# A change to a kernel

A Trainium2 kernel in raw Bass. Each change is traced through the code before it is run; then its result is given, and at the end why.

## The inputs

From the reference program:

~~~python
D_MODEL = 1024
BATCH = 1
SEQ = 1024
DEPTH = 1
N_MIXERS = 3
NORM_EPS = 1e-6
POOL_WINDOWS = (2, 4, 8, 16)
POOL_GROUPS = len(POOL_WINDOWS)
POOL_CH = D_MODEL // POOL_GROUPS
SCONV_WIDTH = 3
SSM_EXPAND = 2
SSM_D_INNER = SSM_EXPAND * D_MODEL
SSM_HEAD_DIM = 64
SSM_HEADS = SSM_D_INNER // SSM_HEAD_DIM
SSM_GROUPS = 4
SSM_STATE = 128
SSM_CONV_WIDTH = 4
SSM_CHUNK = 128
SSM_CONV_DIM = SSM_D_INNER + 2 * SSM_GROUPS * SSM_STATE
SSM_IN_DIM = SSM_D_INNER + SSM_CONV_DIM + SSM_HEADS
MOE_GROUPS = 4
MOE_EXPERTS_PER_GROUP = 8
MOE_EXPERTS = MOE_GROUPS * MOE_EXPERTS_PER_GROUP
MOE_TOP_K = 2
MOE_D_FF = 512
MOE_BLOCK = 128
N_POOL_LAYERS = len(range(0, DEPTH, N_MIXERS))
N_SCONV_LAYERS = len(range(1, DEPTH, N_MIXERS))
N_SSM_LAYERS = len(range(2, DEPTH, N_MIXERS))
kernel_name = "hybrid_pool_conv_ssd_hmoe"
_drawn_inputs = setup_inputs
def setup_inputs(seed: int = 0) -> dict:
    key = jax.random.key(seed)
    ks = jax.random.split(key, 24)
    f32 = jnp.float32
    d = D_MODEL
    def nrm(k, shape, fan_in):
        return jax.random.normal(k, shape, f32) * (fan_in ** -0.5)
    def gain(k, shape):
        return 1.0 + 0.05 * jax.random.normal(k, shape, f32)
    dt0 = jnp.exp(jax.random.uniform(ks[13], (N_SSM_LAYERS, SSM_HEADS), f32)
                  * (np.log(0.1) - np.log(0.001)) + np.log(0.001))
    dt_bias = dt0 + jnp.log(-jnp.expm1(-dt0))
    a_log = jnp.log(jax.random.uniform(ks[14], (N_SSM_LAYERS, SSM_HEADS), f32, 1.0, 16.0))
    return {
        "x": jax.random.normal(ks[0], (BATCH, SEQ, d), f32),
        "norm_mix": gain(ks[1], (DEPTH, d)),
        "norm_ffn": gain(ks[2], (DEPTH, d)),
        "norm_final": gain(ks[3], (d,)),
        "pool_w": nrm(ks[4], (N_POOL_LAYERS, POOL_GROUPS, POOL_CH, POOL_CH), POOL_CH),
        "pool_scale": gain(ks[5], (N_POOL_LAYERS, d)),
        "sconv_in_w": nrm(ks[6], (N_SCONV_LAYERS, d, 3 * d), d),
        "sconv_taps": nrm(ks[7], (N_SCONV_LAYERS, SCONV_WIDTH, d), SCONV_WIDTH),
        "sconv_out_w": nrm(ks[8], (N_SCONV_LAYERS, d, d), d),
        "ssm_in_w": nrm(ks[9], (N_SSM_LAYERS, d, SSM_IN_DIM), d),
        "ssm_conv_w": nrm(ks[10], (N_SSM_LAYERS, SSM_CONV_WIDTH, SSM_CONV_DIM), SSM_CONV_WIDTH),
        "ssm_conv_b": 0.01 * jax.random.normal(ks[11], (N_SSM_LAYERS, SSM_CONV_DIM), f32),
        "ssm_dt_bias": dt_bias,
        "ssm_a_log": a_log,
        "ssm_d": gain(ks[12], (N_SSM_LAYERS, SSM_HEADS)),
        "ssm_norm_w": gain(ks[15], (N_SSM_LAYERS, SSM_D_INNER)),
        "ssm_out_w": nrm(ks[16], (N_SSM_LAYERS, SSM_D_INNER, d), SSM_D_INNER),
        "router_group_w": nrm(ks[17], (DEPTH, d, MOE_GROUPS), d),
        "router_group_b": 0.01 * jax.random.normal(ks[18], (DEPTH, MOE_GROUPS), f32),
        "router_expert_w": nrm(ks[19], (DEPTH, d, MOE_EXPERTS), d),
        "router_expert_b": 0.01 * jax.random.normal(ks[20], (DEPTH, MOE_EXPERTS), f32),
        "expert_w_gu": nrm(ks[21], (DEPTH, MOE_EXPERTS, d, 2 * MOE_D_FF), d),
        "expert_w_down": nrm(ks[22], (DEPTH, MOE_EXPERTS, MOE_D_FF, d), MOE_D_FF),
    }
def setup_inputs(seed=0):
    import zlib
    import numpy as np
    out = dict(_drawn_inputs(seed))
    spreads = {}
    factors = {'router_group_b': 3.305, 'router_expert_b': 4.576}
    for name, (base, spread) in spreads.items():
        noise = np.random.default_rng([zlib.crc32(name.encode()), seed]).standard_normal(out[name].shape)
        drawn = base * np.exp(spread * noise) if base else spread * noise
        out[name] = __import__('jax').numpy.asarray(drawn.astype(out[name].dtype))
    for name, factor in factors.items():
        out[name] = (out[name] * factor).astype(out[name].dtype)
    return out
~~~

## The kernel

This version passes the check below. Parts that the changes do not touch are left out, as marked.

~~~python
from contextlib import ExitStack
import numpy as np
import concourse.bass as bass
from concourse import mybir
def hybrid_pool_moe(nc, x, norm_mix, norm_ffn, norm_final, pool_w, pool_scale,
                    w_rg, b_rg, w_re, b_re, w_gu, w_down, out):
    f32, f32r, bf16, f16 = mybir.dt.float32, mybir.dt.float32r, mybir.dt.bfloat16, mybir.dt.float16
    i32, u32 = mybir.dt.int32, mybir.dt.uint32
    ALU, ACT, AX = mybir.AluOpType, mybir.ActivationFunctionType, mybir.AxisListType.X
    P = 128
    TOKENS, D = x.shape[1], x.shape[2]
    TILES = TOKENS // P
    EPS = 1e-6
    WINDOWS = (2, 4, 8, 16)
    HALO = WINDOWS[-1]
    NG = w_rg.shape[2]
    E = w_re.shape[2]
    NJ = E // NG
    NL = NG + E
    K = 2
    F = w_down.shape[2]
    KD, KF = D // P, F // P
    N = 512
    OVERFLOW, MORE = K * TOKENS // P + 2, TOKENS // P - 1
    BLOCKS = E + OVERFLOW + 1
    PAIR = 2 * D
    PER_STEP = (KD + KF) // 2
    GU_PAIRS = KD // 2
    RAW, SPLIT, XG = 18, 3, 3
    FLIGHT = 4
    H = P // 2
    FIRST_SMALL, LAST_SMALL, EVERY = 5, 27, 2
    SMALLS = (LAST_SMALL - FIRST_SMALL) // EVERY + 1
    HEAD = 4
    RANKED = E - HEAD - 3
    LATE, IN_BANKS = 3, 2
    FREE_STEP = HEAD
    GIVEN = {HEAD: 2}
    LEAN = 18
    SPARE = sum(GIVEN.values())
# ... lines 41 to 44 left out
    normed = nc.dram_tensor("normed", [TOKENS, D], f32).ap()
    total = nc.dram_tensor("total", [TOKENS, D], f32).ap()
    ctx = ExitStack()
    with ctx:
        def sem(name):
            return ctx.enter_context(nc.semaphore(name))
        KB = 1024
        ARENA = 204 * KB
        base = (nc.sbuf_base + 31) // 32 * 32
        ctx.enter_context(nc.sbuf_tensor("arena", [P, ARENA // 4], f32))
        def at(name, shape, dt, offset):
            return nc.alloc_sbuf_tensor_at(name, shape, dt, offset=base + offset)
        def small(name, shape, dt):
            return ctx.enter_context(nc.sbuf_tensor(name, shape, dt))
        SLOT = 4 * PAIR
        raw = [at(f"raw{q}", [P, PAIR], f32, q * SLOT) for q in range(RAW)]
        w_lo = [at(f"w_lo{q}", [P, PAIR], f32r, q * SLOT) for q in range(RAW)]
        HI = RAW * SLOT
        WORK = HI + SPLIT * SLOT
        NFIN = WORK + 32 * KB
        w_hi = at("w_hi", [P, SPLIT, PAIR], f32r, HI)
        nfin = at("nfin", [P, D], f32, NFIN)
        lower = at("lower", [P, D], f32, NFIN)
        MIX_SLOT = RAW - 3
        RES_SLOT = MIX_SLOT - TILES // 2
        RW_SLOT = RES_SLOT - 3
        MIX, RES, RW = MIX_SLOT * SLOT, RES_SLOT * SLOT, RW_SLOT * SLOT
        res = at("res", [P, TILES, D], f32, RES)
        xg = at("xg", [P, XG, D], f32, WORK)
        x_hi = at("x_hi", [P, KD, P], f32r, WORK + 12 * KB)
        x_lo = at("x_lo", [P, KD, P], f32r, WORK + 16 * KB)
        silu = at("silu", [P, F], f32, WORK + 20 * KB)
        hid = at("hid", [P, F], f32, WORK + 22 * KB)
        h_hi = at("h_hi", [P, KF, P], f32r, WORK + 24 * KB)
        h_lo = at("h_lo", [P, KF, P], f32r, WORK + 26 * KB)
        ysb = at("ysb", [P, D], f32, WORK + 28 * KB)
        kept_y = [at(f"kept_y{k}", [P, D], f32, WORK + (12 + 4 * k) * KB) for k in range(IN_BANKS)]
        MAIN = E * PER_STEP
        FIRST = FREE_STEP * PER_STEP - (PER_STEP - GU_PAIRS)
        raw_of, hi_of, raw_free, hi_free, raw_loads = [], [], [], [], []
        in_raw, in_hi, loads = [-1] * RAW, [-1] * SPLIT, [0] * RAW
        for m in range(MAIN):
            for _ in range(next((n for s, n in GIVEN.items() if m == s * PER_STEP - (PER_STEP - GU_PAIRS)), 0)):
                in_hi.append(in_raw.pop())
            r, h = (in_raw.index(min(in_raw)), in_hi.index(min(in_hi))) if m >= FIRST else (m % RAW, m % SPLIT)
            raw_of.append(r)
            hi_of.append(h)
            raw_free.append(in_raw[r] + 1)
            hi_free.append(in_hi[h] + 1)
            loads[r] += 1
            raw_loads.append(16 * loads[r])
            in_raw[r], in_hi[h] = m, m
        end_raw = sorted(range(RAW - SPARE), key=lambda r: in_raw[r])[:TILES // 2 + 1]
        end_free = [in_raw[r] + 1 for r in end_raw]
        END_H = end_raw[TILES // 2]
        h2_hi = at("h2_hi", [P, KF, P], f32r, END_H * SLOT)
        h2_lo = at("h2_lo", [P, KF, P], f32r, END_H * SLOT + 2 * KB)
        end_junk = at("end_junk", [P, D], bf16, END_H * SLOT + 4 * KB)
        XS = 3
        xs = [at(f"xs{n}", [P, XS, D], bf16, HI + n * XS * 2 * KB) for n in range(3)]
        x_rest = at("x_rest", [P, D], f32, HI + 3 * XS * 2 * KB)
        pw_hi = at("pw_hi", [P, KD, 2 * P], f32r, MIX)
        pw_lo = at("pw_lo", [P, KD, 2 * P], f32r, MIX + 8 * KB)
# ... lines 108 to 131 left out
        def room(first, last):
            cursor[0], cursor[1] = first, last
        def tmp(name, shape, dt=f32):
            size = int(np.prod(shape)) * (2 if dt in (bf16, f16) else 4)
            here = cursor[0]
            cursor[0] += (size + 31) // 32 * 32
            assert cursor[0] <= cursor[1], name
            return at(name, [P] + list(shape), dt, here)
        KT = K * TILES
# ... lines 141 to 183 left out
        BINS = OVERFLOW + 1
        PAD = E // 2
# ... lines 186 to 227 left out
        psum = ctx.enter_context(nc.psum_tensor("psum", [P, 8, N], f32))
        bank = lambda b, n=1: psum[:, b:b + n, :].rearrange("p b n -> p (b n)")
        PT, PY, NXT, LG, MISC, SLOTS = bank(0, 2), bank(2, 2), bank(4, 2), bank(6), bank(7), bank(0)
        GU, Y, XT, HT = bank(0, 2), bank(2, 2), bank(4, 2), bank(6)
        OVER_Y, OVER_HT = bank(6, 2), bank(4)
        OVER_SLOTS, OVER_GATES = bank(4), bank(5)
        BOTH_T = MISC[0:2 * E, 2 * E:2 * E + P]
        BOTH_POS = MISC[:, 6 * E:8 * E]
        BOTH_SMALL = MISC[0:H, 8 * E:8 * E + 2 * SMALLS].rearrange("p (n c) -> p n c", n=2)
        ORDER, PLACES = (HT[:, n * E:(n + 1) * E] for n in range(2))
# ... lines 238 to 305 left out
        raw_in = [sem(f"raw_in{i}") for i in range(RAW)]
        hi_done = sem("hi_done")
        lo_done = sem("lo_done")
        pair_used = sem("pair_used")
# ... lines 310 to 334 left out
        def expert(s):
            swapped = {0: E - 1, E - 1: 0, 3 * NJ - 1: E - LATE, E - LATE: 3 * NJ - 1}
            return swapped.get(s, s) if isinstance(s, int) else s
        def is_small(s0):
            return FIRST_SMALL <= s0 <= LAST_SMALL and (s0 - FIRST_SMALL) % EVERY == 0
        def small_turn(q0, turn):
            return turn + (q0 - FIRST_SMALL) // EVERY
        def pair(s, j):
            if isinstance(s, int) and s == 0:
                return j
            if isinstance(s, int) and s == E:
                return PER_STEP * E - (PER_STEP - GU_PAIRS) + (j - GU_PAIRS)
            return s * PER_STEP + (j - (PER_STEP - GU_PAIRS))
        def raw_at(s0, j):
            return raw_of[pair(s0, j)]
        def hi_at(s0, j):
            h = hi_of[pair(s0, j)]
            return w_hi[:, h, :] if h < SPLIT else w_lo[RAW - 1 - (h - SPLIT)][:]
        def start(s):
            return s * PER_STEP - (PER_STEP - GU_PAIRS)
        def lead(s):
            return 2 if s < LEAN else 1
        def pw_low(eng, h):
            half = slice(h * KD // 2, (h + 1) * KD // 2)
            eng.tensor_tensor(pw_lo[:, half, :], pw[:, half, :], pw_hi[:, half, :].bitcast(f32),
                              ALU.subtract).then_inc(pw_split, 1)
        def bc(ap, axis, shape):
            return ap.unsqueeze(axis).to_broadcast(shape)
        def by_k(ap):
            return ap.rearrange("p (k i) -> p k i", k=K)
        def landed(q, turn):
            return raw_loads[q]
        def parts(s0):
            return [j for j in range(PER_STEP) if (j < GU_PAIRS or s0 > 0) and (j >= GU_PAIRS or s0 < E)]
        def main_steps(step):
            for s in range(E + 1):
                step(s, s, 0)
        def h_split_at(s0):
            return GU_PAIRS if s0 == 1 else 2
        def place(m):
            s, j = next((s, j) for s in range(FREE_STEP, E + 1) for j in parts(s) if pair(s, j) == m)
            return s, s, j
        def up_to(following, one, s, n):
            while following[0] < min(start(s) + n, MAIN):
                one(*place(following[0]))
                following[0] += 1
        def late_tile(k):
            return xg[:, (E - LATE + k) % XG, :]
        def end_tile(i):
            return raw[end_raw[i // 2]][:, (i % 2) * D:(i % 2 + 1) * D]
        @block.sync
        def _(sp):
            def load_x(i):
                sp.dma_start(res[:, i, :], x_rows[i * P:(i + 1) * P, :]).then_inc(x_in[i], 16)
# ... lines 389 to 394 left out
            sp.dma_start(nf_all[:], norm_ffn.to_broadcast([P, D])).then_inc(nf_in, 16)
            sp.dma_start(nf_cols[:], norm_ffn.rearrange("a (p k) -> (a p) k", k=KD)).then_inc(router_w_in, 16)
            sp.dma_start(wr_g[:], w_rg[0].rearrange("(p k) e -> p (k e)", k=KD)).then_inc(router_w_in, 16)
            sp.dma_start(wr_e[:], w_re[0].rearrange("(p k) e -> p (k e)", k=KD)).then_inc(router_w_in, 16)
            for i in range(3, TILES):
                load_x(i)
            sp.dma_start(bias[:, 0:NG], b_rg.to_broadcast([P, NG])).then_inc(bias_in, 16)
            sp.dma_start(bias[:, NG:NL], b_re.to_broadcast([P, E])).then_inc(bias_in, 16)
            def load(s, s0, j, e):
                q = raw_at(s0, j)
                src = gu_rows if j < GU_PAIRS else dn_rows
                c = j if j < GU_PAIRS else j - GU_PAIRS
                sp.dma_start(raw[q][:], src[bass.ds(e, 1), :, c * PAIR:(c + 1) * PAIR]
                             .rearrange("a p n -> (a p) n")).then_inc(raw_in[q], 16)
            def expert_of(s):
                if isinstance(s, int) and not HEAD <= s < HEAD + RANKED:
                    return expert(s)
                where = slice(s, s + 1) if isinstance(s, int) else bass.ds(s, 1)
                return sp.value_load(order[0:1, where], min_val=0, max_val=E - 1)
            def step(s, s0, turn):
                if s0 == HEAD:
                    sp.wait_ge(order_made, 1)
                e_up = expert_of(s) if s0 < E else None
                e_down = expert_of(s - 1) if s0 > 0 else None
                for j in parts(s0):
                    if isinstance(s, int) and pair(s, j) == RW_SLOT:
                        sp.wait_ge(pw_split, 2)
                    if isinstance(s, int) and RES_SLOT <= pair(s, j) < MIX_SLOT:
                        for i in (2 * (pair(s, j) - RES_SLOT), 2 * (pair(s, j) - RES_SLOT) + 1):
                            sp.wait_ge(res_made, i + 1)
                            sp.dma_start(total[i * P:(i + 1) * P, :], res[:, i, :])\
                                .then_inc(res_stored, 16)
                        sp.wait_ge(nx_made, i + 1)
                        sp.wait_ge(nx_turned, i + 1)
                        sp.wait_ge(res_stored, 16 * (i + 1))
                    if isinstance(s, int) and pair(s, j) == MIX_SLOT:
                        sp.wait_ge(mixed, TILES)
                        for g in range(XG - 1):
                            sp.wait_ge(gathered[g], 16)
                    if isinstance(s, int) and s >= FREE_STEP:
                        sp.wait_ge(pair_used, raw_free[pair(s, j)])
                    elif not (isinstance(s, int) and pair(s, j) < RAW):
                        sp.wait_ge(pair_used, pair(s, j) - RAW + 1)
                    before = pair(s0, j) - FLIGHT
                    if before >= 0:
                        sp.wait_ge(raw_in[raw_of[before]], landed(before, turn))
                    load(s, s0, j, e_up if j < GU_PAIRS else e_down)
            main_steps(step)
            sp.wait_ge(hid_made, LAST_SMALL + 1)
            sp.dma_start(nfin[:], norm_final.rearrange("(a d) -> a d", a=1).to_broadcast([P, D]))\
                .then_inc(nfin_in, 16)
            sp.wait_ge(over_made, 1)
            n = sp.value_load(n_over[0:1, 0:1], min_val=0, max_val=OVERFLOW)
            def finish(turn):
                for i in range(TILES):
                    sp.wait_ge(pair_used, end_free[i // 2])
                    sp.dma_start(end_tile(i), total[i * P:(i + 1) * P, :]).then_inc(y_in[i], 16)
                for i in range(TILES):
                    sp.wait_ge(out_made, turn * TILES + i + 1)
                    sp.dma_start(out_rows[i * P:(i + 1) * P, :], end_tile(i)).then_inc(out_stored, 16)
            sp.wait_ge(y_stored, 16 * (E - LATE))
            finish(0)
            with sp.If(n):
                sp.wait_ge(out_stored, 16 * TILES)
                sp.wait_ge(late_stored, 16 * LATE)
                sp.wait_ge(over_listed, 1)
                sp.wait_ge(pair_used, MAIN)
                with sp.Fori(0, n) as v:
                    e = sp.value_load(over_e[0:1, bass.ds(v, 1)], min_val=0, max_val=E - 1)
                    for j in range(PER_STEP):
                        sp.wait_ge(pair_used, v * PER_STEP + (MAIN - PER_STEP + j + 1))
                        src = gu_rows if j < GU_PAIRS else dn_rows
                        c = j if j < GU_PAIRS else j - GU_PAIRS
                        sp.dma_start(raw[j][:], src[bass.ds(e, 1), :, c * PAIR:(c + 1) * PAIR]
                                     .rearrange("a p n -> (a p) n")).then_inc(raw_in[j], 16)
                sp.wait_ge(y_stored, n * 16 + 16 * E)
                sp.wait_ge(pair_used, n * PER_STEP + MAIN)
                finish(1)
                sp.wait_ge(out_stored, 2 * 16 * TILES)
# ... lines 474 to 476 left out
        def _(pool):
            chain = [0]
            def link(ins):
                chain[0] += 1
                ins.then_inc(consts, 1)
                pool.wait_ge(consts, chain[0])
# ... lines 483 to 508 left out
            nc.gpsimd.affine_select(out=tri[:], in_=tri[:], compare_op=ALU.is_gt, fill=0.0,
                                    base=0, pattern=[[1, P]], channel_multiplier=-1)
            def slot_ranks(where):
                nc.gpsimd.iota(where, [[1, 4], [4, 8], [32, 2], [H, 2]], base=0, channel_multiplier=0,
                               allow_small_or_imprecise_dtypes=True)
            def tokens(where):
                return nc.gpsimd.iota(where, [[0, K], [P, TILES]], base=-TOKENS, channel_multiplier=1,
                                      allow_small_or_imprecise_dtypes=True)
# ... lines 517 to 524 left out
            STATIC = 1 << 16
# ... lines 526 to 544 left out
            def store(i):
                pool.wait_ge(nx_made, i + 1)
                pool.dma_start(normed[i * P:(i + 1) * P, :], nx[:, i % 2, :])\
                    .then_inc(nx_stored[i % 2], 16)
# ... lines 549 to 552 left out
            def last_row(s, more):
                return TOKENS - 1 if isinstance(s, int) else pool.snap((s | (more * TOKENS - 1)) & (TOKENS - 1))
            def column(s):
                return slice(s, s + 1) if isinstance(s, int) else bass.ds(s, 1)
            def gather_rows(g, rows, most, slots=P):
                pool.indirect_dma_start(
                    out=xg[0:slots, g, :], out_offset=None, in_=normed[:, :],
                    in_offset=bass.IndirectOffsetOnAxis(ap=rows[0:slots].bitcast(u32), axis=0),
                    bounds_check=most, oob_is_err=False).then_inc(gathered[g], 16)
            def gather(s, g, copies, rows):
                nc.gpsimd.tensor_copy(src_now[:, g:g + 1], rows).then_inc(idx_now, 1)
                pool.wait_ge(idx_now, copies)
                gather_rows(g, src_now[:, g:g + 1], last_row(s, 1))
            def scatter_rows(rows, most, slots=P):
                pool.indirect_dma_start(
                    out=total[:, :], out_offset=bass.IndirectOffsetOnAxis(ap=rows[0:slots].bitcast(u32), axis=0),
                    in_=ysb[0:slots, :], in_offset=None, bounds_check=most, oob_is_err=False,
                    compute_op=ALU.add).then_inc(y_stored, 16)
            def put(col, copies):
                nc.gpsimd.tensor_copy(gate_now[:], gate_all[:, col]).then_inc(gate_put, 1)
                nc.gpsimd.tensor_copy(dst_now[:], src_all[:, col]).then_inc(idx_now, 1)
                pool.wait_ge(idx_now, copies)
            def first_scatter():
                pool.wait_ge(gates_made, 1)
                put(column(expert(0)), 2)
                pool.wait_ge(res_stored, 16 * TILES)
                pool.wait_ge(y_copied, 1)
                scatter_rows(dst_now[:], TOKENS - 1)
            def scatter(s):
                pool.wait_ge(y_stored, s * 16)
                pool.wait_ge(y_copied, s + 1)
                scatter_rows(src_all[:, column(s)], TOKENS - 1, H if is_small(s) else P)
            def further_scatter(s, copies):
                pool.wait_ge(y_stored, s * 16)
                put(column(s), copies)
                pool.wait_ge(y_copied, s - 1)
                scatter_rows(dst_now[:], last_row(s, 2))
            pool.wait_ge(tables_made, 1)
            for s in range(XG):
                gather_rows(s, src_all[:, column(expert(s))], TOKENS - 1)
            def step(s, s0, turn):
                if s == 1:
                    first_scatter()
                    pool.wait_ge(pos_made, 1)
                if s < E - XG:
                    pool.wait_ge(x_turned, s + 1)
                    if s == 0:
                        gather(XG, 0, 1, src_all[:, column(expert(XG))])
                    else:
                        gather_rows(s % XG, src_all[:, column(s + XG)], TOKENS - 1, H if is_small(s + XG) else P)
                if 1 < s <= E - LATE:
                    scatter(s - 1)
# ... lines 605 to 607 left out
            def late_rows(k):
                return bass.IndirectOffsetOnAxis(ap=src_all[:, column(E - LATE + k)].bitcast(u32), axis=0)
# ... lines 610 to 620 left out
            with pool.If(n):
                pool.wait_ge(late_stored, 16 * LATE)
                pool.wait_ge(pair_used, MAIN)
                pool.wait_ge(y_copied, E - IN_BANKS)
                for k, kept in enumerate((ysb[:], kept_y[0][:], kept_y[1][:])):
# ... lines 626 to 645 left out
        def _(act):
            chain = [0]
            def sum_squares(where, rows, i, sums):
                chain[0] += 1
                nc.scalar.activation(where, rows, ACT.Square, accum_out=sums[:, i:i + 1])\
                    .then_inc(act_step, 1)
            def root(i, sums, roots):
                act.wait_ge(act_step, chain[0])
                return nc.scalar.activation(roots[:, i:i + 1], sums[:, i:i + 1], ACT.Sqrt,
                                            scale=1.0 / D, bias=eps[:])
            def root_mean_square(where, rows, i, sums, roots):
                sum_squares(where, rows, i, sums)
                return root(i, sums, roots)
            def square(i):
                act.wait_ge(x_in[i], 16)
                root_mean_square(junk[:], res[:, i, :], i, ss, rs).then_inc(squares, 1)
            def split_x(i):
                act.wait_ge(scales, i + 1)
                if i >= XS:
                    act.wait_ge(pooled, i - XS + 2)
                nc.scalar.activation(xs[0][:, i % XS, :], res[:, i, :], ACT.Identity,
                                     scale=rs[:, i:i + 1]).then_inc(xs_first, 1)
            def split_rest(i):
                act.wait_ge(rest_made, i + 1)
                nc.scalar.activation(xs[1][:, i % XS, :], x_rest[:], ACT.Copy).then_inc(xs_second, 1)
            def split_pooled(i):
                act.wait_ge(pooled, i + 1)
                if i >= 2:
                    act.wait_ge(mixed, i - 1)
                nc.scalar.activation(pt_hi[i % 2][:].rearrange("p k t -> p (k t)"), PT, ACT.Copy)\
                    .then_inc(pt_hi_done, 1)
            def square_2(i):
                act.wait_ge(res_made, i + 1)
                root_mean_square(junk[:], res[:, i, :], i, ss2, rs2).then_inc(squares2, 1)
            def copy_turned(i):
                act.wait_ge(nx_turned, i + 1)
                if i >= 2:
                    act.wait_ge(logits_done, i - 1)
                nc.scalar.activation(nxT[:, i % 2, :, :].rearrange("p k t -> p (k t)"), NXT, ACT.Copy)\
                    .then_inc(nxT_copied, 1)
            def router_exps():
                act.wait_ge(g_shift, 1)
                nc.scalar.activation(gexp[:], g_below[:], ACT.Exp).then_inc(g_exp, 1)
                act.wait_ge(e_shift, 1)
                nc.scalar.activation(t8[3][:], t8[2][:], ACT.Exp).then_inc(e_exp, 1)
                nc.scalar.activation(warm[:, 1:2], eps[:], ACT.Silu)
            def split_pair(s, s0, j, turn=0):
                q = raw_at(s0, j)
                act.wait_ge(raw_in[q], landed(pair(s0, j), turn))
                if isinstance(s, int) and s >= FREE_STEP:
                    act.wait_ge(pair_used, hi_free[pair(s, j)])
                elif not (isinstance(s, int) and pair(s, j) < SPLIT):
                    act.wait_ge(pair_used, pair(s, j) - SPLIT + 1)
                nc.scalar.activation(hi_at(s0, j), raw[q][:], ACT.Copy).then_inc(hi_done, 1)
            act.wait_ge(consts, 1)
            nc.scalar.activation(root_of_eps[:], eps[:], ACT.Sqrt)
            square(0)
            split_x(0)
            split_rest(0)
            def split_pool_w(h):
                act.wait_ge(pw_made, h + 1)
                half = slice(h * KD // 2, (h + 1) * KD // 2)
                nc.scalar.activation(pw_hi[:, half, :], pw[:, half, :], ACT.Copy).then_inc(pw_hi_done, 1)
            split_pool_w(0)
            square(1)
            split_pool_w(1)
# ... lines 712 to 736 left out
            def split_x_block(s, few=False):
                act.wait_ge(x_turned, s + 1)
                if few:
                    nc.scalar.activation(x_hi[:, :, 0:H], XT.rearrange("p (k t) -> p k t", k=KD)[:, :, 0:H],
                                         ACT.Copy).then_inc(x_hi_done, 1)
                else:
                    nc.scalar.activation(x_hi[:].rearrange("p k t -> p (k t)"), XT, ACT.Copy)\
                        .then_inc(x_hi_done, 1)
            def copy_lower(s, gu_end):
                act.wait_ge(pair_used, gu_end)
                act.wait_ge(hid_made, s)
                nc.scalar.activation(lower[0:H, :], GU[H:P, :], ACT.Copy).then_inc(lower_copied, 1)
            def split_first_x():
                for h, (turned, split) in enumerate(((half_x_turned, half_x_hi_done), (x_turned, x_hi_done))):
                    half = slice(h * KD // 2, (h + 1) * KD // 2)
                    act.wait_ge(turned, 1)
                    nc.scalar.activation(x0_hi[:, half, :].rearrange("p k t -> p (k t)"),
                                         XT[:, h * N:(h + 1) * N], ACT.Copy).then_inc(split, 1)
            def silu_block(s, gu_end, gu=GU):
                act.wait_ge(pair_used, gu_end)
                if not (isinstance(s, int) and s == 0):
                    act.wait_ge(hid_made, s)
                nc.scalar.activation(silu[:], gu[:, 0:F], ACT.Silu).then_inc(silu_done, 1)
            def silu_of_sums(s, turn):
                act.wait_ge(summed, turn + 1)
                act.wait_ge(hid_made, s)
                nc.scalar.activation(silu[0:H, :], lower[0:H, 0:F], ACT.Silu).then_inc(silu_done, 1)
            def split_h_block(s, dn_end, turned=HT, hi=h_hi):
                act.wait_ge(hid_turned, s + 1)
                if dn_end is not None:
                    act.wait_ge(pair_used, dn_end)
                nc.scalar.activation(hi[:].rearrange("p k t -> p (k t)"), turned, ACT.Copy)\
                    .then_inc(h_hi_done, 1)
            def copy_y(gates, dn_end, stored, y=Y):
                act.wait_ge(pair_used, dn_end)
                if stored is not None:
                    act.wait_ge(y_stored, stored * 16)
                nc.scalar.activation(ysb[:], y, ACT.Identity, scale=gates).then_inc(y_copied, 1)
            def gates_of_y(s):
                if s == 0:
                    act.wait_ge(gate_put, 1)
                if s == 1:
                    act.wait_ge(pos_made, 1)
            def early_step(s):
                for j in parts(s):
# ... lines 782 to 797 left out
                    if s == 0 and j == GU_PAIRS - 1:
# ... lines 799 to 802 left out
                        for m in (2, 3):
                            split_pair(1, 1, m)
            def step(s, s0, turn):
                if s < FREE_STEP:
                    early_step(s)
# ... lines 808 to 826 left out
                if s == E - 1:
                    act.wait_ge(pair_used, start(s))
                    act.wait_ge(y_stored, 16 * (E - LATE))
                    col = E - LATE
                    nc.scalar.activation(ysb[:], Y, ACT.Identity, scale=gate_all[:, col:col + 1])\
                        .then_inc(y_copied, 1)
            def final_square(i, turn):
                act.wait_ge(y_in[i], 16 * (turn + 1))
                root_mean_square(end_junk[:], end_tile(i), i, ss, rs).then_inc(squares3, 1)
            split_next = [FIRST]
# ... lines 837 to 839 left out
            def late_squares(k):
                act.wait_ge(late_sum, k + 1)
                root_mean_square(end_junk[:], late_tile(k), k, ss2, rs2).then_inc(late_square, 1)
# ... lines 843 to 849 left out
            with act.If(n):
                act.wait_ge(pair_used, MAIN)
                for k, y in enumerate((Y, GU)):
                    kept = kept_y[k][:]
                    col = E - IN_BANKS + k
                    nc.scalar.activation(kept, y, ACT.Identity, scale=gate_all[:, col:col + 1]).then_inc(late_kept, 1)
                with act.Fori(0, n) as v:
                    first = v * PER_STEP + MAIN
                    def over_pair(j):
                        act.wait_ge(raw_in[j], v * 16 + 16 * (loads[j] + 1))
                        act.wait_ge(pair_used, first + (j - SPLIT + 1))
                        nc.scalar.activation(w_hi[:, j % SPLIT, :], raw[j][:], ACT.Copy)\
                            .then_inc(hi_done, 1)
                    split_x_block(v + E)
                    for j in range(GU_PAIRS):
# ... lines 865 to 874 left out
        def _(dve):
            chain = [0]
            def link(ins):
                chain[0] += 1
                ins.then_inc(dve_step, 1)
                dve.wait_ge(dve_step, chain[0])
            V = nc.vector
            def scale_x(i):
                dve.wait_ge(squares, i + 1)
                V.reciprocal(rs[:, i:i + 1], rs[:, i:i + 1]).then_inc(scales, 1)
            def make_rest(i):
                dve.wait_ge(xs_first, i + 1)
                if i >= 1:
                    dve.wait_ge(xs_split, i)
                V.scalar_tensor_tensor(x_rest[:], res[:, i, :], rs[:, i:i + 1], xs[0][:, i % XS, :],
                                       ALU.mult, ALU.subtract).then_inc(rest_made, 1)
            def split_rest(i):
                dve.wait_ge(xs_second, i + 1)
                V.tensor_tensor(xs[2][:, i % XS, :], x_rest[:], xs[1][:, i % XS, :], ALU.subtract)\
                    .then_inc(xs_split, 1)
            def pooled_low(i):
                dve.wait_ge(pt_hi_done, i + 1)
                V.tensor_tensor(pt_lo[i % 2][:].rearrange("p k t -> p (k t)"), PT,
                                pt_hi[i % 2][:].rearrange("p k t -> p (k t)").bitcast(f32), ALU.subtract)\
                    .then_inc(pt_split, 1)
# ... lines 900 to 916 left out
            def make_pool_w(h):
                for c in range(h * KD // 2, (h + 1) * KD // 2):
                    g = c // 2
                    last = V.scalar_tensor_tensor(pw[:, c, :], pw_in[:, c, :], nm[:, c:c + 1],
                                                  PY[:, g * 2 * P:(g + 1) * 2 * P], ALU.mult, ALU.mult)
                last.then_inc(pw_made, 1)
# ... lines 923 to 939 left out
            def add_mixed(i):
                dve.wait_ge(mixed, i + 1)
                if i == 0:
                    for g in range(NG):
                        c = slice(g * 2 * P, (g + 1) * 2 * P)
                        last = V.scalar_tensor_tensor(res[:, i, c], PY[:, c], fix0[:, g:g + 1],
                                                      res[:, i, c], ALU.mult, ALU.add)
                else:
                    last = V.tensor_tensor(res[:, i, :], PY, res[:, i, :], ALU.add)
                last.then_inc(res_made, 1)
            def norm_2(m):
                dve.wait_ge(squares2, m + 1)
                link(V.reciprocal(rs2[:, m:m + 1], rs2[:, m:m + 1]))
                if m >= 2:
                    dve.wait_ge(nx_stored[m % 2], 16 * (m // 2))
                V.scalar_tensor_tensor(nx[:, m % 2, :], res[:, m, :], rs2[:, m:m + 1], nf_all[:],
                                       ALU.mult, ALU.mult).then_inc(nx_made, 1)
            def low_pair(s, s0, j):
                q = raw_at(s0, j)
                dve.wait_ge(hi_done, pair(s, j) + 1)
                V.tensor_tensor(w_lo[q][:], raw[q][:], hi_at(s0, j).bitcast(f32), ALU.subtract)\
                    .then_inc(lo_done, 1)
            def take_logits(i0, i1, last_bank):
                n = i1 - i0
                i = slice(i0, i1)
                sums = last_bank[:, 0:n * NL].rearrange("p (i e) -> p i e", e=NL)
                dve.wait_ge(logits_done, i1)
                link(V.tensor_tensor(logit[:, i, :], sums, bc(rs2[:, i], 2, [P, n, NL]), ALU.mult))
                link(V.tensor_tensor(logit[:, i, :], logit[:, i, :], bc(bias[:], 1, [P, n, NL]), ALU.add))
            def choose(i0, i1):
                n = i1 - i0
                i = slice(i0, i1)
                S4, S8, S48 = [P, n, NG], [P, n, NJ], [P, n, NG, NJ]
# ... lines 973 to 975 left out
                of_group, second, scratch = (t[:, i, :] for t in t64)
                def first_max(onehot, src, top, scratch, count, shape):
                    link(V.tensor_reduce(top, src, AX, ALU.max))
                    link(V.tensor_tensor(scratch, src, bc(top, 2, shape), ALU.is_lt))
                    link(V.scalar_tensor_tensor(scratch, scratch, float(count), bc(iota_b[:, 0:count], 1, shape),
                                                ALU.mult, ALU.add))
                    link(V.tensor_reduce(t8[7][:, i], scratch, AX, ALU.min))
                    return V.tensor_tensor(onehot, scratch, bc(t8[7][:, i], 2, shape), ALU.is_equal)
# ... lines 984 to 1041 left out
            V.tensor_tensor(g_below[:], logit[:, :, 0:NG], bc(t8[0][:], 2, [P, TILES, NG]), ALU.subtract)\
                .then_inc(g_shift, 1)
            V.tensor_tensor(t8[2][:], t8[4][:], t8[1][:], ALU.subtract).then_inc(e_shift, 1)
            def sort_experts():
                rows = slice(0, 2 * E)
# ... lines 1047 to 1058 left out
            def take_order():
                dve.wait_ge(ordered, 1)
                V.tensor_copy(order[0:1, :], ORDER[0:1, :]).then_inc(order_made, 1)
                V.tensor_scalar(extra[:], PLACES, float(SMALLS), float(H), ALU.is_lt, ALU.mult)
            def tables_by_expert():
                dve.wait_ge(gates_slotted, 1)
                V.tensor_copy(gate_all[:, 0:E], MISC[:, 0:E]).then_inc(gates_made, 1)
                V.tensor_copy(both[:, 0:E], src_all[:, 0:E])
                V.tensor_copy(both[:, E:2 * E], MISC[:, 0:E]).then_inc(both_made, 1)
            def turned_tables():
                dve.wait_ge(both_done, 1)
                V.tensor_copy(both_turned[0:2 * E, :], BOTH_T).then_inc(both_copied, 1)
            def tables_by_step():
                dve.wait_ge(placed, 1)
                dve.wait_ge(idx_now, 2)
                dve.wait_ge(gate_put, 1)
                small_cols = slice(FIRST_SMALL, LAST_SMALL + 1, EVERY)
                V.tensor_copy(src_all[:, 0:E], BOTH_POS[:, 0:E])
                link(V.tensor_copy(gate_all[:, 0:E], BOTH_POS[:, E:2 * E]))
                V.tensor_copy(src_all[0:H, small_cols], BOTH_SMALL[:, 0, :])
                V.tensor_copy(gate_all[0:H, small_cols], BOTH_SMALL[:, 1, :]).then_inc(pos_made, 1)
            def overflow_count():
                link(V.tensor_tensor(counts[:], counts[:], extra[:], ALU.add))
                link(V.tensor_tensor(over[:], bc(counts[:], 2, [P, E, MORE]),
                                     bc(steps7[:], 1, [P, E, MORE]), ALU.is_gt))
                link(V.tensor_reduce(n_over_f[:], over[:].rearrange("p e n -> p (e n)"), AX, ALU.add))
                V.tensor_copy(n_over[:], n_over_f[:]).then_inc(over_made, 1)
# ... lines 1086 to 1103 left out
                def over_link(ins):
                    steps[0] += 1
                    ins.then_inc(over_step, 1)
                    dve.wait_ge(over_step, steps[0])
# ... lines 1108 to 1148 left out
            def low_x(s, few=False):
                dve.wait_ge(x_hi_done, s + 1)
                if few:
                    V.tensor_tensor(x_hi[:, :, H:P], XT.rearrange("p (k t) -> p k t", k=KD)[:, :, 0:H],
                                    x_hi[:, :, 0:H].bitcast(f32), ALU.subtract).then_inc(x_split, 1)
                    return
                V.tensor_tensor(x_lo[:].rearrange("p k t -> p (k t)"), XT,
                                x_hi[:].rearrange("p k t -> p (k t)").bitcast(f32), ALU.subtract)\
                    .then_inc(x_split, 1)
            def low_first_x():
                for h, (done, split) in enumerate(((half_x_hi_done, half_x_split), (x_hi_done, x_split))):
                    half = slice(h * KD // 2, (h + 1) * KD // 2)
                    dve.wait_ge(done, 1)
                    V.tensor_tensor(x0_lo[:, half, :].rearrange("p k t -> p (k t)"), XT[:, h * N:(h + 1) * N],
                                    x0_hi[:, half, :].rearrange("p k t -> p (k t)").bitcast(f32), ALU.subtract)\
                        .then_inc(split, 1)
            def add_lower(turn):
                dve.wait_ge(lower_copied, turn + 1)
                V.tensor_tensor(lower[0:H, :], GU[0:H, :], lower[0:H, :], ALU.add).then_inc(summed, 1)
            def hidden_of_sums(s):
                dve.wait_ge(silu_done, s + 1)
                dve.wait_ge(hid_turned, s)
                V.tensor_tensor(hid[0:H, :], silu[0:H, :], lower[0:H, F:2 * F], ALU.mult).then_inc(hid_made, 1)
            def hidden(s, gu=GU):
                dve.wait_ge(silu_done, s + 1)
                if not (isinstance(s, int) and s == 0):
                    dve.wait_ge(hid_turned, s)
                V.tensor_tensor(hid[:], silu[:], gu[:, F:2 * F], ALU.mult).then_inc(hid_made, 1)
            def low_h(s, turned=HT, hi=h_hi, lo=h_lo):
                dve.wait_ge(h_hi_done, s + 1)
                V.tensor_tensor(lo[:].rearrange("p k t -> p (k t)"), turned,
                                hi[:].rearrange("p k t -> p (k t)").bitcast(f32), ALU.subtract)\
                    .then_inc(h_split, 1)
            def early_step(s):
                for j in parts(s):
# ... lines 1184 to 1203 left out
                    if s == 0 and j == GU_PAIRS - 1:
# ... lines 1205 to 1209 left out
                        low_pair(1, 1, 3)
            def step(s, s0, turn):
                if s < FREE_STEP:
                    early_step(s)
# ... lines 1214 to 1228 left out
                else:
                    low_h(s - 1)
            def final_norm(i, turn):
                dve.wait_ge(squares3, turn * TILES + i + 1)
                link(V.reciprocal(rs[:, i:i + 1], rs[:, i:i + 1]))
                V.scalar_tensor_tensor(end_tile(i), end_tile(i), rs[:, i:i + 1], nfin[:],
                                       ALU.mult, ALU.mult).then_inc(out_made, 1)
            def late_add_copied():
                dve.wait_ge(late_in[0], 16)
                dve.wait_ge(y_copied, E - IN_BANKS)
                V.tensor_tensor(late_tile(0), ysb[:], late_tile(0), ALU.add).then_inc(late_sum, 1)
            def late_add(k, y, dn_end):
                col = E - LATE + k
                dve.wait_ge(late_in[k], 16)
                dve.wait_ge(pair_used, dn_end)
                V.scalar_tensor_tensor(late_tile(k), y, gate_all[:, col:col + 1], late_tile(k),
                                       ALU.mult, ALU.add).then_inc(late_sum, 1)
# ... lines 1246 to 1249 left out
            def late_norm(k):
                dve.wait_ge(late_square, k + 1)
                link(V.reciprocal(rs2[:, k:k + 1], rs2[:, k:k + 1]))
                V.scalar_tensor_tensor(late_tile(k), late_tile(k), rs2[:, k:k + 1], nfin[:],
                                       ALU.mult, ALU.mult).then_inc(late_made, 1)
# ... lines 1255 to 1264 left out
            with dve.If(n):
                overflow_tables()
                with dve.Fori(0, n) as v:
                    def over_pair(j):
                        dve.wait_ge(hi_done, v * PER_STEP + (MAIN + j + 1))
                        V.tensor_tensor(w_lo[j][:], raw[j][:],
                                        w_hi[:, j % SPLIT, :].bitcast(f32), ALU.subtract)\
                            .then_inc(lo_done, 1)
# ... lines 1273 to 1282 left out
        def _(pe):
# ... lines 1284 to 1291 left out
            def every(rows, k, c):
                return rows.rearrange("t (p k) -> t k p", k=k)[:, c, :]
# ... lines 1294 to 1321 left out
            def turn_tile(i):
                pe.wait_ge(res_made, i + 1)
                if i >= 1:
                    pe.wait_ge(nxT_copied, i)
                for c in range(KD):
                    last = nc.tensor.transpose(NXT[:, c * P:(c + 1) * P], every(res[:, i, :], KD, c), ident[:])
                last.then_inc(nx_turned, 1)
            def logits_tile(i):
                pe.wait_ge(nxT_copied, i + 1)
                if i == 0:
                    pe.wait_ge(wr_made, 1)
                sums = PT[:, 0:NL] if i == TILES - 1 else LG[:, i * NL:(i + 1) * NL]
                for c in range(KD):
                    last = mm(sums, nxT[:, i % 2, c, :], wr[:, c, :],
                              start=(c == 0), stop=(c == KD - 1))
                last.then_inc(logits_done, 1)
            def keep_warm(n, where=PY):
                for _ in range(n):
                    mm(where[:, 0:P], ident[:], ident[:], start=True, stop=True)
# ... lines 1341 to 1373 left out
            def products(dst, hi, lo, j0, chunks, b_hi, b_lo):
                for c in range(2):
                    ch = j0 + c
                    for a, b in ((hi, b_hi), (hi, b_lo), (lo, b_hi)):
                        for n in range(2):
                            last = mm(dst[:, n * N:(n + 1) * N], a[:, ch, :],
                                      b[:, c * D + n * N:c * D + (n + 1) * N],
                                      start=(ch == 0 and a is hi and b is b_hi),
                                      stop=(ch == chunks - 1 and a is lo))
                return last
            def few_products(dst, parts_of, j0, chunks, b_hi, b_lo):
                for c in range(2):
                    ch = j0 + c
                    for b in (b_hi, b_lo):
                        for n in range(2):
                            last = mm(dst[:, n * N:(n + 1) * N], parts_of[:, ch, :],
                                      b[:, c * D + n * N:c * D + (n + 1) * N],
                                      start=(ch == 0 and b is b_hi), stop=(ch == chunks - 1 and b is b_lo))
                return last
            def order_experts():
                pe.wait_ge(permed, 1)
                mm(PLACES, ones[0:E, :], over_them[0:E, :], start=True, stop=True)
                mm(ORDER[0:1, :], e_col[0:E, :], perm[0:E, 0, :], start=True, stop=True).then_inc(ordered, 1)
            def turn_tables():
                pe.wait_ge(both_made, 1)
                nc.tensor.transpose(BOTH_T, both[:], ident[:]).then_inc(both_done, 1)
            def place_tables():
                pe.wait_ge(both_copied, 1)
                small_cols = slice(FIRST_SMALL, LAST_SMALL + 1, EVERY)
                rows = slice(0, 2 * E)
                first = both_turned[rows, :].rearrange("p (r c) -> p c r", c=2)[:, 0, :]
                mm(BOTH_POS, both_turned[rows, :], perm[rows, :, :].rearrange("p n e -> p (n e)"),
                   start=True, stop=True)
                mm(BOTH_SMALL, first, perm[rows, :, small_cols], start=True, stop=True).then_inc(placed, 1)
            def slot_gates():
                pe.wait_ge(gate_of_made, 1)
                for n in range(KT):
                    for m in range(3):
                        last = mm(MISC[:, 0:E], is_row[:, n, :], gate_of[m][:, n, :],
                                  start=(n == 0 and m == 0), stop=(n == KT - 1 and m == 2))
                last.then_inc(gates_slotted, 1)
            def turn_x(s, g, landed):
                pe.wait_ge(gathered[g], landed)
                if not (isinstance(s, int) and s == 0):
                    pe.wait_ge(x_split, s)
                for c in range(KD):
                    last = nc.tensor.transpose(XT[:, c * P:(c + 1) * P],
                                               every(xg[:, g, :], KD, c), ident[:])
                    if isinstance(s, int) and s == 0 and c == KD // 2 - 1:
                        last.then_inc(half_x_turned, 1)
                last.then_inc(x_turned, 1)
            def turn_h(s, turned=HT):
                pe.wait_ge(hid_made, s + 1)
                if not (isinstance(s, int) and s == 0):
                    pe.wait_ge(h_split, s)
                for c in range(KF):
                    last = nc.tensor.transpose(turned[:, c * P:(c + 1) * P], every(hid[:], KF, c), ident[:])
                last.then_inc(hid_turned, 1)
            def gu_pair(s, j, q, b_hi, b_lo, few=False):
                if isinstance(s, int) and s == 0:
# ... lines 1434 to 1437 left out
                    pe.wait_ge(lo_done, q + 1)
                    products(Y, x0_hi, x0_lo, 2 * j, KD, b_hi, b_lo).then_inc(pair_used, 1)
                    return
                if j == 0:
# ... lines 1442 to 1451 left out
            def dn_pair(s, j, q, b_hi, b_lo, y=Y, copied=None, hi=h_hi, lo=h_lo):
                if j == 0:
                    pe.wait_ge(h_split, s + 1)
                    if not (isinstance(s, int) and s in (0, E - 1)):
                        pe.wait_ge(y_copied, s if copied is None else copied)
                pe.wait_ge(lo_done, q + 1)
                products(y, hi, lo, 2 * j, KF, b_hi, b_lo).then_inc(pair_used, 1)
# ... lines 1459 to 1504 left out
_INS = ["x", "norm_mix", "norm_ffn", "norm_final", "pool_w", "pool_scale", "router_group_w",
        "router_group_b", "router_expert_w", "router_expert_b", "expert_w_gu", "expert_w_down"]
def kernel(**inputs):
# ... lines 1508 to 1511 left out
    for name in _INS:
        a = np.ascontiguousarray(inputs[name])
        arrays[f"in_{name}"] = a
        args.append(nc.dram_tensor(f"in_{name}", a.shape, mybir.dt.from_np(a.dtype), kind="ExternalInput").ap())
    out = nc.dram_tensor("out", inputs["x"].shape, mybir.dt.float32, kind="ExternalOutput").ap()
# ... lines 1517 to 1520 left out
~~~

## The check

Each version is built for the chip and then run in the instruction-level simulator with its race detector on. The run must end, and the outputs must be finite and agree with the reference within bounds. A version can fail by a data race, a semaphore race, a deadlock, NaN or inf, wrong values, a read of memory that it has not written, or a refusal by the build. The simulator fills memory that was never written with NaN and refuses most reads of bytes that still belong to an earlier tile.

## Change 1, to the kernel above

~~~diff
--- before.py
+++ after.py
@@ -59,6 +59,7 @@
         SLOT = 4 * PAIR
         raw = [at(f"raw{q}", [P, PAIR], f32, q * SLOT) for q in range(RAW)]
         w_lo = [at(f"w_lo{q}", [P, PAIR], f32r, q * SLOT) for q in range(RAW)]
+        raw_two = [at(f"raw_two{q}", [P, 2 * PAIR], f32, 2 * q * SLOT) for q in range(RAW // 2)]
         HI = RAW * SLOT
         WORK = HI + SPLIT * SLOT
         NFIN = WORK + 32 * KB
@@ -81,7 +82,7 @@
         kept_y = [at(f"kept_y{k}", [P, D], f32, WORK + (12 + 4 * k) * KB) for k in range(IN_BANKS)]
         MAIN = E * PER_STEP
         FIRST = FREE_STEP * PER_STEP - (PER_STEP - GU_PAIRS)
-        raw_of, hi_of, raw_free, hi_free, raw_loads = [], [], [], [], []
+        raw_of, hi_of, raw_free, hi_free, raw_loads, raw_sem = [], [], [], [], [], []
         in_raw, in_hi, loads = [-1] * RAW, [-1] * SPLIT, [0] * RAW
         for m in range(MAIN):
             for _ in range(next((n for s, n in GIVEN.items() if m == s * PER_STEP - (PER_STEP - GU_PAIRS)), 0)):
@@ -91,8 +92,11 @@
             hi_of.append(h)
             raw_free.append(in_raw[r] + 1)
             hi_free.append(in_hi[h] + 1)
-            loads[r] += 1
-            raw_loads.append(16 * loads[r])
+            with_next = m >= RAW
+            raw_sem.append(r - r % 2 if with_next else r)
+            if not (with_next and m % 2):
+                loads[raw_sem[m]] += 1
+            raw_loads.append(16 * loads[raw_sem[m]])
             in_raw[r], in_hi[h] = m, m
         end_raw = sorted(range(RAW - SPARE), key=lambda r: in_raw[r])[:TILES // 2 + 1]
         end_free = [in_raw[r] + 1 for r in end_raw]
@@ -404,7 +408,9 @@
                 q = raw_at(s0, j)
                 src = gu_rows if j < GU_PAIRS else dn_rows
                 c = j if j < GU_PAIRS else j - GU_PAIRS
-                sp.dma_start(raw[q][:], src[bass.ds(e, 1), :, c * PAIR:(c + 1) * PAIR]
+                n = 1 if pair(s0, j) < RAW else 2
+                where = raw[q] if n == 1 else raw_two[q // 2]
+                sp.dma_start(where[:], src[bass.ds(e, 1), :, c * PAIR:(c + n) * PAIR]
                              .rearrange("a p n -> (a p) n")).then_inc(raw_in[q], 16)
             def expert_of(s):
                 if isinstance(s, int) and not HEAD <= s < HEAD + RANKED:
@@ -431,13 +437,14 @@
                         sp.wait_ge(mixed, TILES)
                         for g in range(XG - 1):
                             sp.wait_ge(gathered[g], 16)
-                    if isinstance(s, int) and s >= FREE_STEP:
-                        sp.wait_ge(pair_used, raw_free[pair(s, j)])
-                    elif not (isinstance(s, int) and pair(s, j) < RAW):
-                        sp.wait_ge(pair_used, pair(s, j) - RAW + 1)
+                    if pair(s, j) >= RAW:
+                        if pair(s, j) % 2:
+                            continue
+                        assert raw_of[pair(s, j)] % 2 == 0 and raw_of[pair(s, j) + 1] == raw_of[pair(s, j)] + 1
+                        sp.wait_ge(pair_used, raw_free[pair(s, j) + 1])
                     before = pair(s0, j) - FLIGHT
                     if before >= 0:
-                        sp.wait_ge(raw_in[raw_of[before]], landed(before, turn))
+                        sp.wait_ge(raw_in[raw_sem[before]], landed(before, turn))
                     load(s, s0, j, e_up if j < GU_PAIRS else e_down)
             main_steps(step)
             sp.wait_ge(hid_made, LAST_SMALL + 1)
@@ -691,7 +698,7 @@
                 nc.scalar.activation(warm[:, 1:2], eps[:], ACT.Silu)
             def split_pair(s, s0, j, turn=0):
                 q = raw_at(s0, j)
-                act.wait_ge(raw_in[q], landed(pair(s0, j), turn))
+                act.wait_ge(raw_in[raw_sem[pair(s0, j)]], landed(pair(s0, j), turn))
                 if isinstance(s, int) and s >= FREE_STEP:
                     act.wait_ge(pair_used, hi_free[pair(s, j)])
                 elif not (isinstance(s, int) and pair(s, j) < SPLIT):
~~~

### Trace

1. The hunks, in order.
- Hunk 1 adds `raw_two[q]`, nine tensors `[P, 2 * PAIR]` f32 at offset `2 * q * SLOT`, aliasing `raw[2q]`, `raw[2q+1]` and their `w_lo`.
- Hunk 2 adds the list `raw_sem`.
- Hunk 3 changes the slot loop: for `m >= RAW` the semaphore is the even slot's, and `loads` counts only even `m`.
- Hunk 4 makes `load` move two pairs into `raw_two[q // 2]` for pairs from 18 on, incrementing `raw_in[q]`.
- Hunk 5 replaces the sync queue's two `pair_used` waits with: skip odd pairs, an assert on `raw_of`, a wait on `raw_free[m + 1]`; the `FLIGHT` wait uses `raw_sem`.
- Hunk 6 makes `split_pair` wait on `raw_in[raw_sem[...]]`.

2. Constants. D = 1024, KD = 8, KF = 4, PAIR = 2048, SLOT = 8192 bytes, PER_STEP = 6, GU_PAIRS = 4, E = 32, MAIN = 192, FIRST = 4·6 − 2 = 22, RAW = 18. `pair(0, j) = j` for j = 0..3; `pair(s, j) = 6s + j − 2` for s = 1..31; `pair(32, j) = 190 + (j − 4)`. Since 6s − 2 is even, m has the parity of j. An even m therefore has m + 1 in the same step and of the same kind: (0,1), (2,3) from `gu_rows`, (4,5) from `dn_rows`.

3. Source range. gu: c = 0 gives columns 0:4096, c = 2 gives 4096:8192; the old code reached `(3 + 1) * PAIR` = 8192. dn: c = 0 gives 0:4096, the old reach `(1 + 1) * PAIR`. Both halves use the same expert `e`. In bounds, and the first half lands at slot q, the second at slot q + 1, as `raw_two[q // 2]` begins at `q * SLOT` for even q and is 16 KiB long. The DMA is f32 to f32 from the sync queue, no cast. No space is added: nine times 16 KiB is the same 144 KiB of `arena`.

4. Can the assert fail? It needs `raw_of[m]` even and `raw_of[m + 1]` one above, for even m ≥ 18. For m = 18..21, `m % RAW` gives 0..3. At m = 22, `in_hi.append(in_raw.pop())` runs twice: slots 17 and 16 leave, holding 17 and 16. `in_raw` is then [18, 19, 20, 21, 4, 5, ..., 15]. The minimum picks slot 4 for m = 22, 5 for 23, up to 15 for 33; then slot 0 for 34 (holds 18). So r = (m − 18) mod 16 from m = 18 on. Middle: m = 100 gives 82 mod 16 = 2, m = 101 gives 3. Last: m = 190 gives 172 mod 16 = 12, m = 191 gives 13. Sixteen is even, so parity is kept and the assert holds throughout.

5. Semaphore counts. m = 0..17 each add one to their own slot, `raw_loads` = 16. m = 18: `raw_sem` 0, `loads[0]` = 2, value 32; m = 19: `raw_sem` 0, no count, value 32. m = 34 and 35: 48. `load` runs only for even m ≥ 18, where q = `raw_sem[m]`, so `then_inc(raw_in[q], 16)` matches. `split_pair` for m = 19 waits `raw_in[0] >= 32`, the full count of the DMA that filled slot 1. Odd semaphores stay at 16.

6. Two DMAs in flight on one semaphore? The Trainium skill, "DMA: Bandwidth & Descriptors", warns that a later DMA's increments can then fill an earlier one's count. The load of m = 34 on `raw_in[0]` waits `pair_used >= raw_free[35]` = 20, so pair 19 was multiplied, which follows `lo_done`, `hi_done` and the activation's wait for 32 on both 18 and 19. The sync queue's own wait on `raw_in[0] >= 32` (`before` = 18 at m = 22) is earlier in its program. For m = 18, the value 16 was awaited at m = 4 (`before` = 0). One DMA per semaphore at a time.

7. Overwrite of a live slot. Load m writes slots r and r + 1, last read by the matmuls through `w_lo`. The wait is `raw_free[m + 1] = in_raw[r + 1] + 1`. m = 18: 1 + 1 = 2, pairs 0 and 1 done; the old waits were 1 and 2. m = 20: 4. m = 22: 6. m = 34: 20. m = 190: previous holder of slot 13 is 175, wait 176. `pair_used` is incremented on the last matmul of each pair, and the Trainium skill, "TensorE: Matmul & The Clock Gate", states that matmuls finish in program order, so the larger count covers slot r too. The removed waits were conditional on pair ≥ 18 (FIRST = 22 for the first branch), so pairs below 18 lose nothing.

8. Does `continue` skip other waits? The blocks for `RW_SLOT`, `RES_SLOT` and `MIX_SLOT` stand above it and concern pairs 8, 11..14 and 15, all below 18 and loaded singly. The second use of those slots (m = 26..33) follows `pair_used` on their first pair. Slots 16 and 17 would be `raw_two[8]`; `q // 2` peaks at 7, so the slots lent to `hi_at` are never rewritten. The skipped `FLIGHT` wait for odd m is `before` = m − 4, odd: for m ≥ 23 the same semaphore and value as the even neighbour's. For m = 19, 21 the waits on `raw_in[15]`, `raw_in[17]` go; they guard nothing, since those semaphores get no further increment, and `split_pair` still waits on them.

9. Deadlock? Load m now needs pair m − 15 used (m − 17 early on) rather than m − 16. Those pairs were loaded long before; the split of pair k needs `pair_used >= hi_free[k]`, at most five back. Could sync-queue blocking starve earlier work? The stores to `total` are issued at pairs 11..14, before m = 18. `order_made` is awaited at step 4 (m = 22) as before; the load of m = 20 waits for `pair_used` 4, where the old load of m = 21 waited for 4 ahead of it. Every old `pair_used` wait at odd m merely moved one load earlier, and pair m is needed only 15 pairs later. No cycle appears in the printed lines. The bodies of `early_step`, `step` and `gu_pair` are partly left out.

10. Overflow loop. `over_pair` waits `raw_in[j] >= v * 16 + 16 * (loads[j] + 1)`, j = 0..5, with the new `loads`. Slot 0: m = 0, 18, 34, ..., 178 gives 12 increments, `loads[0]` = 12. Slot 1: one increment, `loads[1]` = 1. The overflow loads still go singly to `raw[j]` on `raw_in[j]`, after `pair_used >= MAIN`. Counts agree. `end_raw` and `end_free` derive from `in_raw`, unchanged.

11. Names. Bytes written as `raw_two` are read as `raw[q]`. Both come from `alloc_sbuf_tensor_at` over the same addresses, and for pairs from 18 on no DMA writes under the name `raw[q]`. The reader is ordered behind the writer by step 5, and the bytes are wholly written, so the values are right. `raw[0..15]` were each written under their own name at m = 0..15, then rewritten in place as `w_lo`. The passing code has `low_pair` read `hi_at(...)`, and for slots 16 and 17 the writer and reader share the name `w_lo`; so a read under a name other than the last writer's is not shown there. The simulator refuses most reads of bytes that still belong to an earlier tile. Here the last writer of slot 0 at m = 18 is `raw_two0`, and `split_pair` reads `raw0`, whose own data was displaced by `w_lo0` and then `raw_two0`. In the old code each reload under `raw[q]` reclaimed the bytes for that name; that reclaim is gone.

12. Weighing. Indices, counts, slot reuse and progress all close. The one open point is step 11: the first read of `raw[0][:]` in `split_pair` for pair 18 meets bytes last written as `raw_two0`, on every schedule, and no printed line rewrites them as `raw0`. No race or hang precedes it. The forecast is a refused read of bytes held by another tensor; should ownership go by address only, `act.wait_ge(raw_in[raw_sem[...]], ...)` closes the access and the version passes.

Verdict before the run: it reads memory that it has not written, or goes out of bounds (chance of passing: 42 in 100).

### Result

The version read memory that it had not written, or went out of bounds.

~~~text
RuntimeError: Attempt to read data for sbuf tensor raw0_49 (id: 7) accessed memory that's potentially conflicting with
  - raw_two0_85 (line 56, 
~~~

## Trying a fix

Step 11 found it: the message's raw0_49 is the `raw[0][:]` operand, raw_two0_85 the name the paired load wrote. The message is cut after "line 56,". `split_pair` and `low_pair` must both read pairs from `RAW` on through `raw_two`; overflow loads already write `raw[j]`.

~~~diff
--- before.py
+++ after.py
@@ -352,4 +352,9 @@
         def raw_at(s0, j):
             return raw_of[pair(s0, j)]
+        def raw_pair(s0, j):
+            q = raw_at(s0, j)
+            if pair(s0, j) < RAW:
+                return raw[q][:]
+            return raw_two[q // 2][:, (q % 2) * PAIR:(q % 2 + 1) * PAIR]
         def hi_at(s0, j):
             h = hi_of[pair(s0, j)]
@@ -704,5 +709,5 @@
                 elif not (isinstance(s, int) and pair(s, j) < SPLIT):
                     act.wait_ge(pair_used, pair(s, j) - SPLIT + 1)
-                nc.scalar.activation(hi_at(s0, j), raw[q][:], ACT.Copy).then_inc(hi_done, 1)
+                nc.scalar.activation(hi_at(s0, j), raw_pair(s0, j), ACT.Copy).then_inc(hi_done, 1)
             act.wait_ge(consts, 1)
             nc.scalar.activation(root_of_eps[:], eps[:], ACT.Sqrt)
@@ -965,5 +970,5 @@
                 q = raw_at(s0, j)
                 dve.wait_ge(hi_done, pair(s, j) + 1)
-                V.tensor_tensor(w_lo[q][:], raw[q][:], hi_at(s0, j).bitcast(f32), ALU.subtract)\
+                V.tensor_tensor(w_lo[q][:], raw_pair(s0, j), hi_at(s0, j).bitcast(f32), ALU.subtract)\
                     .then_inc(lo_done, 1)
             def take_logits(i0, i1, last_bank):
~~~

Both readers now use the name of the last writer, at the same addresses, so values, counts and space stay as they were. The new risk is that `w_lo[0]` takes half of `raw_two[0]` before the other half is read. The passing kernel does the like with `raw[11]` over part of `res`, so ownership appears to go by bytes. A left-out direct read of `raw`, or a race hidden so far, remains possible but unlikely. Chance of passing: 86 in 100.

The patched version passed the check.

The run confirms that with both readers on the last writer's name the check passes, with writes by part of a tensor allowed; the patched version was not run on a chip. No wait, address or instruction order changes: the patch only quiets the check, while the program does the same. It gives up nothing of the paired loads. Neither reader's hunk was tested alone, and the run does not show that the overflow loop, which needs no mending, ran.

## Why change 1 failed

The rule comes from the check and the message: most reads are refused when the bytes were last written as another tensor, even at equal addresses. Before the change every load wrote `raw[q][:]` itself, which protected both readers. By the code, only the checker objects: the bytes are the same, and `act.wait_ge(raw_in[raw_sem[...]], ...)` orders the read behind the full DMA count. A chip run was not made.

The trace in hindsight. Step 11 decided it, and the runs settle step 12's doubt: ownership goes by tensor name, not by address alone. The patched version keeps all waits of the change, agreeing with the conclusions of steps 4 to 9 in the simulator; whether the overflow loop of step 10 ran is not shown.

Step 9 is false in two numbers. "needs pair m − 15 used (m − 17 early on) rather than m − 16": the new numbers hold (even m = 18..32 wait for pair m − 17), but the old code needed m − 18 there, and m − 16 only from 34 on. "at most five back": `hi_free[22]` = 17 and `hi_free[23]` = 18, so the splits of pairs 22 and 23 need pairs 16 and 17, six back; five holds from pair 24 on.

Step 9 also rested on the partly left-out `early_step`, `step` and `gu_pair`.

To carry over. When a change writes SBUF bytes through a new tensor placed with `alloc_sbuf_tensor_at` over an existing one, list every later reader of those bytes and check that it reads through the tensor that last wrote them.
